# A change to a kernel

A Trainium2 kernel in raw Bass. Each change is traced through the code before it is run; then its result is given, and at the end why.

## The inputs

From the reference program:

~~~python
D_MODEL = 1024
BATCH = 1
SEQ = 256
DEPTH = 1
DEC_BATCH = 1
DEC_SEQ = 64
PAST_LEN = 256
CHUNK = 64
EPS = 1e-6
GDN_HEADS = 4
GDN_DK = 128
GDN_DV = 128
CONV_W = 4
GDN_QK = GDN_HEADS * GDN_DK
GDN_VW = GDN_HEADS * GDN_DV
CONV_DIM = 2 * GDN_QK + GDN_VW
MLA_HEADS = 4
Q_RANK = 384
KV_RANK = 256
NOPE_DIM = 128
ROPE_DIM = 64
V_DIM = 128
QK_DIM = NOPE_DIM + ROPE_DIM
ROPE_THETA = 10000.0
Q_BLOCK = 128
MIX_WIDTH = GDN_VW + MLA_HEADS * V_DIM
IN_WIDTH = CONV_DIM + GDN_VW + 2 * GDN_HEADS + Q_RANK + KV_RANK + ROPE_DIM
N_MEM = 256
MEM_HEADS = 4
MEM_HEAD_DIM = 128
N_EXPERTS = 32
TOP_K = 4
D_FF = D_MODEL
SWIGLU_ALPHA = 1.702
SWIGLU_LIMIT = 7.0
MOE_BLOCK = 128
kernel_name = 'hybrid_gdn_mla_memxattn_moe_stream_step'
F32 = jnp.float32
~~~

The reference program's inputs, by name, type and shape:

~~~text
x_prompt: float32 [1, 256, 1024]
x_sample: float32 [1, 64, 1024]
cache_kv_latent: float32 [1, 1, 256, 256]
cache_k_rope: float32 [1, 1, 256, 64]
state_gdn: float32 [1, 1, 4, 128, 128]
state_conv: float32 [1, 1, 3, 1536]
cache_mem_k: float32 [1, 1, 256, 4, 128]
cache_mem_v: float32 [1, 1, 256, 4, 128]
mem_prompt: float32 [1, 256, 1024]
norm_mix: float32 [1, 1024]
w_in: float32 [1, 1024, 2760]
conv_w: float32 [1, 4, 1536]
a_log: float32 [1, 4]
dt_bias: float32 [1, 4]
gdn_norm: float32 [1, 128]
q_a_norm: float32 [1, 384]
w_qb: float32 [1, 384, 768]
kv_a_norm: float32 [1, 256]
w_kvb: float32 [1, 256, 1024]
q_norm: float32 [1, 192]
k_nope_norm: float32 [1, 128]
k_rope_norm: float32 [1, 64]
w_out: float32 [1, 1024, 1024]
norm_mem: float32 [1, 1024]
mem_norm: float32 [1, 1024]
w_mq: float32 [1, 1024, 512]
w_mk: float32 [1, 1024, 512]
w_mv: float32 [1, 1024, 512]
mq_norm: float32 [1, 128]
mk_norm: float32 [1, 128]
w_mo: float32 [1, 512, 1024]
norm_ffn: float32 [1, 1024]
w_router: float32 [1, 1024, 32]
b_router: float32 [1, 32]
w_gu: float32 [1, 32, 1024, 2048]
b_gu: float32 [1, 32, 2048]
w_down: float32 [1, 32, 1024, 1024]
b_down: float32 [1, 32, 1024]
~~~

## The kernel

This version passes the check below. Parts that the changes do not touch are left out, as marked.

~~~python
from contextlib import ExitStack
import numpy as np
import concourse.bass as bass
from concourse import mybir
F32 = mybir.dt.float32
BF16 = mybir.dt.bfloat16
I32 = mybir.dt.int32
ALU = mybir.AluOpType
ACT = mybir.ActivationFunctionType
AX = mybir.AxisListType.X
P = 128
D = 1024
KD = D // P
SEQ, DEC, PAST = 256, 64, 256
T = SEQ + DEC
TB = (T + P - 1) // P
CH = 64
NC = T // CH
CONV_DIM, CW = 1536, 4
NU, NZ = CONV_DIM // P, 4
H, HD = 4, 128
Q_RANK, KV_RANK, ROPE = 384, 256, 64
QK = HD + ROPE
# ... lines 24 to 26 left out
CLW = Q_RANK + KV_RANK + ROPE
NKEY = SEQ + PAST + DEC
# ... lines 29 to 41 left out
def constants():
# ... lines 43 to 53 left out
    half = ROPE // 2
# ... lines 55 to 66 left out
def trunk_kernel(nc, x_prompt, x_sample, cache_kv_latent, cache_k_rope, state_gdn, state_conv, cache_mem_k,
# ... lines 68 to 72 left out
    with ctx:
# ... lines 74 to 76 left out
        def sem(name):
            if name not in sems:
                sems[name] = ctx.enter_context(nc.semaphore(name))
            return sems[name]
        ONCE = {
            "tensor": ["ab_tr", "gcum_mm", "gbc_mm", "sum_mm", "lg_mm", "rank_mm", "cnt_mm", "gt_tr", "start_mm",
                       "list_mm"],
            "scalar": ["beta_ready", "egc_ready", "ebc_ready", "kpe_ev", "gt_ev"],
            "vector": ["upad_ready", "state0", "gb_ready", "sp_abs", "g_ready", "g2_ready", "gcum_ready",
                       "diff_ready", "dec_ready", "qg_ready", "kneg_ready", "kd_ready", "cq_ready", "lat_ready",
                       "kpe_ready", "b3_ready", "mask_ready", "top_ready", "gate_ready", "tot_ready", "hot_ready",
                       "list_ready", "y_final"],
        }
        def mark(name):
            return sem(next(engine for engine in ONCE if name in ONCE[engine]) + "_events")
        def at(name):
            engine = next(engine for engine in ONCE if name in ONCE[engine])
            return sem(engine + "_events"), ONCE[engine].index(name) + 1
# ... lines 95 to 97 left out
        W = sb("weights", 24576)
        V = sb("stream", 8192)
        R = sb("small_weights", 4352)
        X = sb("x", TB * D)
        XS = sb("scaled", TB * D)
        HM = sb("hT", KD * T)
        KV = sb("mem_kv", 4096)
        CO = sb("const", C_N)
        GN = sb("gain_rows", 768)
        GC = sb("gain_cols", 64)
        SM = sb("stats", 480)
        PS = [ctx.enter_context(nc.psum_tensor(f"bank{i}", [P, 512], F32)) for i in range(8)]
# ... lines 110 to 114 left out
        cos = CO[:, C_COS:C_COS + 96].rearrange("p (b f) -> p b f", b=TB)
        sin = CO[:, C_SIN:C_SIN + 96].rearrange("p (b f) -> p b f", b=TB)
        minus_half = CO[:, C_MH:C_MH + 1]
        amask = CO[:, C_AM:C_AM + P]
        g_kva, g_q, g_kr, g_mk = GN[:, 0:256], GN[:, 256:448], GN[:, 448:512], GN[:, 512:640]
# ... lines 120 to 122 left out
        c_qa, c_kn, c_gdn, c_mq = GC[:, 32:35], GC[:, 35:36], GC[:, 36:37], GC[:, 37:38]
# ... lines 124 to 132 left out
        cl = V[:, 5192:5192 + TB * CLW].rearrange("p (b n) -> p b n", b=TB)
# ... lines 134 to 156 left out
        ktok = W[0:CH, 5120:7680].rearrange("p (c n) -> p c n", c=NC)
# ... lines 158 to 167 left out
        cqT = W[:, 15360:16320].rearrange("p (k t) -> p k t", k=3)
        latT = HM[:, 1280:2432].rearrange("p (k t) -> p k t", k=2)
        kT = W[:, 16384:18688].rearrange("p (h t) -> p h t", h=H)
        vk = W[:, 18688:21248].rearrange("p (b n) -> p b n", b=5)
        qTn = W[:, 21248:22528].rearrange("p (h t) -> p h t", h=H)
        qTr = W[0:ROPE, 22528:23808].rearrange("p (h t) -> p h t", h=H)
        kpeT = W[0:ROPE, 23808:24384]
        gstate = X[:, 0:1024].rearrange("p (s n) -> p s n", s=2)
        qraw = X[:, 1024:1792]
        lat_past = X[:, 1792:2304].rearrange("p (b n) -> p b n", b=2)
        kpe_past = X[:, 2304:2432].rearrange("p (b n) -> p b n", b=2)
        otok = X[0:CH, 2432:2944]
        vnew = XS[0:CH, 2560:3072]
        gb = SM[0:CH, 160:200].rearrange("p (c n) -> p c n", c=NC)
        gts = SM[0:CH, 200:220]
        beta = SM[0:CH, 220:240]
# ... lines 184 to 187 left out
        t20b = SM[0:CH, 320:340]
        eal = SM[0:CH, 340:344]
        st = SM[:, 344:364]
        ssq = SM[:, 364:376]
        eglast = SM[:, 380:400]
# ... lines 193 to 203 stand in the diff
        cs_out = XS[0:3, :].rearrange("p (s n) -> p s n", s=2)
        wmq_sb = W[:, 16384:20480].rearrange("p (k n) -> p k n", k=KD)
        wmo_sb = W[:, 20480:24576].rearrange("p (k n) -> p k n", k=4)
        gu_sb = W[:, 0:16384].rearrange("p (k n) -> p k n", k=KD)
        dn_sb = W[:, 16384:24576].rearrange("p (k n) -> p k n", k=KD)
# ... lines 209 to 247 left out
        def bcast(ap, shape, *axes):
            for a in axes:
                ap = ap.unsqueeze(a)
# ... lines 251 to 257 stand in the diff
            for b in range(TB):
                rows = P if b < 2 else DEC
                qs = slice(b * P, b * P + rows)
                ks = slice(0, (b + 1) * P) if b < 2 else slice(SEQ, NKEY)
                vs = [vk[:, i, h * P:(h + 1) * P] for i in range(b + 1)] if b < 2 else \
                    [vk[:, 2, h * P:(h + 1) * P], vk[:, 3, h * P:(h + 1) * P], vk[0:DEC, 4, h * P:(h + 1) * P]]
                mla_units.append((rows, [(qTn[:, h, qs], kT[:, h, ks]), (qTr[:, h, qs], kpeT[:, ks])],
                                  ks.stop - ks.start, b < 2, vs, hT[:, H + h, qs]))
# ... lines 266 to 271 stand in the diff
        def _(sp):
            def load(dst, src, name):
                sp.dma_start(dst, src).then_inc(sem(name), 16)
            def k_major(w, k0, k1):
                return w[k0 * P:k1 * P, :].rearrange("(k p) n -> p k n", p=P)
            def b_major(a):
# ... lines 278 to 283 stand in the diff
            load(x3[:, 0:2, :], b_major(x_prompt[0]), "ld_x")
            load(x3[0:DEC, 2, :], x_sample[0], "ld_x")
            for n in range(2):
                load(w_in_sb[:, 4 * n:4 * n + 4, :], k_major(w_in[0], 4 * n, 4 * n + 4), f"ld_win{n}")
            load(wqb_sb, k_major(w_qb[0], 0, 3), "ld_wq")
# ... lines 289 to 297 left out
            sp.dma_start(b_major(p_mk[0, 0].rearrange("t h d -> t (h d)")), mk_out).then_inc(sem("st_mk"), 16)
            sp.wait_ge(sem("mv_ready"), 2)
            sp.dma_start(b_major(p_mv[0, 0].rearrange("t h d -> t (h d)")), vm_p).then_inc(sem("st_out"), 16)
            sp.wait_ge(sem("state_new"), 4)
            sp.dma_start(p_s[0, 0].rearrange("h k v -> k h v"), gstate[:, 0, :].rearrange("p (h v) -> p h v", h=H))\
              .then_inc(sem("st_state"), 16)
            sp.wait_ge(sem("state_new"), 5)
            sp.dma_start(s_s[0, 0].rearrange("h k v -> k h v"), gstate[:, 1, :].rearrange("p (h v) -> p h v", h=H))\
              .then_inc(sem("st_state"), 16)
            sp.wait_ge(*at("lat_ready"))
            sp.dma_start(b_major(p_lat[0, 0]), cl[:, 0:2, 384:640]).then_inc(sem("st_lat"), 16)
            sp.dma_start(s_lat[0, 0], cl[0:DEC, 2, 384:640]).then_inc(sem("st_lat"), 16)
            sp.wait_ge(*at("kpe_ready"))
            sp.dma_start(b_major(p_kpe[0, 0]), cl[:, 0:2, 640:704]).then_inc(sem("st_lat"), 16)
            sp.dma_start(s_kpe[0, 0], cl[0:DEC, 2, 640:704]).then_inc(sem("st_lat"), 16)
            sp.wait_ge(sem("gdn_mix"), NC)
            sp.wait_ge(sem("st_lat"), 64)
            sp.wait_ge(sem("cl_tr"), 7)
# ... lines 316 to 361 left out
            for j in range(NC):
                dst = yp[0, j * CH:(j + 1) * CH, :] if j < SEQ // CH else ys[0]
                for half in range(2):
                    sp.dma_start(dst[:, 512 * half:512 * half + 512], yacc[64 * half:64 * half + 64, j, :])\
                      .then_inc(sem("st_out"), 16)
            for name, n in (("st_state", 2), ("st_lat", 4), ("st_conv", 2), ("st_mk", 1), ("st_out", 1 + 2 * NC)):
# ... lines 368 to 374 stand in the diff
                done[0] += 1
                pool.tensor_tensor(tile, tile, minus_half[0:tile.shape[0], :].broadcast_to(list(tile.shape)), ALU.pow).then_inc(sem("root_ready"), 1)
            def head_roots(n, rows, heads):
                for _ in range(n):
                    root(st[0:rows, 0:heads])
            root(st[:, 0:2])
# ... lines 381 to 395 stand in the diff
            def run(out, in_, func=ACT.Copy, **kw):
                return act.activation(out, in_, func, **kw)
            act.dma_start(conv7[0:3, :], state_conv[0, 0]).then_inc(sem("ld_rows"), 16)
            act.dma_start(conv7[3:7, :], conv_w[0]).then_inc(sem("ld_rows"), 16)
            for src, r0, nr in ((norm_mix, 0, 8), (norm_mem, 8, 8), (mem_norm, 16, 8), (norm_ffn, 24, 8),
                                (q_a_norm, 32, 3), (k_nope_norm, 35, 1), (gdn_norm, 36, 1), (mq_norm, 37, 1)):
                act.dma_start(g_rows[r0:r0 + nr, :], src[0].rearrange("(k p) -> k p", p=P)).then_inc(sem("ld_rows"), 16)
            for src, c0, n in ((kv_a_norm, 0, 256), (q_norm, 256, 192), (k_rope_norm, 448, 64), (mk_norm, 512, 128),
                               (b_router, 640, 32), (dt_bias, 672, 4), (a_log, 676, 4)):
                act.dma_start(GN[:, c0:c0 + n], src.broadcast_to([P, n])).then_inc(sem("ld_gn"), 16)
            def squares(src, b, col, junk, tag):
                run(junk, src[:, b, :], ACT.Square, accum_out=ssq[:, col:col + 1]).then_inc(sem(tag), 1)
# ... lines 408 to 450 left out
            for f in range(NU + NZ + 3):
                if f <= NU + NZ:
                    act.wait_ge(sem("u_mm"), f + 1)
                    src = PS[2 + f % 3]
# ... lines 455 to 464 left out
            for n in range(2 * TB):
                b, half = n // 2, n % 2
# ... lines 467 to 469 left out
                run(cl[0:rows, b, c0:c1], PS[n % 2][0:rows, 0:c1 - c0]).then_inc(sem("cl_ev"), 1)
            act.wait_ge(*at("gb_ready"))
            run(beta.rearrange("p (c h) -> p c h", c=NC), gb[:, :, H:2 * H], ACT.Sigmoid).then_inc(mark("beta_ready"), 1)
# ... lines 473 to 475 left out
            run(t20b, t20b, ACT.Exp, scale=-1.0).then_inc(sem("sp_act"), 1)
# ... lines 477 to 479 left out
            run(egc, gcum, ACT.Exp).then_inc(mark("egc_ready"), 1)
# ... lines 481 to 483 left out
            m.then_inc(mark("ebc_ready"), 1)
            act.wait_ge(*at("diff_ready"))
# ... lines 486 to 488 left out
            run(sq8[:, :, 0:SEQ], upad[:, 0:8, 0:SEQ], ACT.Square).then_inc(sem("sq_ready"), 1)
            run(sq8[:, :, SEQ:T], upad[:, 0:8, SEQ + 3:SEQ + 3 + DEC], ACT.Square).then_inc(sem("sq_ready"), 1)
            act.wait_ge(sem("rows_tr"), NORM["x"] + KD)
            for n in range(2 * NC):
                c = n // 2
                act.wait_ge(sem("kv_tr"), n + 1)
                run((vtok if n % 2 else ktok)[:, c, :], PS[3 + n % 4][0:CH, :]).then_inc(sem("kv_ev"), 1)
# ... lines 496 to 499 left out
            act.wait_ge(*at("qg_ready"))
# ... lines 501 to 507 left out
            for c in range(NC):
# ... lines 509 to 553 stand in the diff
                        rows, terms, nkeys, masked, vs, out = units[n]
# ... lines 555 to 557 left out
                        run(prob[0:rows, n % 2, 0:nkeys], PS[n % 2][0:rows, 0:nkeys], ACT.Exp, scale=scale,
# ... lines 559 to 584 left out
            for k in range(KD):
                feature_major(k, (6, 7), "x2n", hT, None, c_mem, T)
            act.wait_ge(sem("rows_tr"), NORM["x2n"] + KD)
# ... lines 588 to 593 stand in the diff
                act.wait_ge(sem("qmT_tr"), b + 1)
                run(qmT[:, :, b * P:b * P + rows], PS[4 + b % 2][:, :].rearrange("p (h t) -> p h t", h=H)[:, :, 0:rows],
                    scale=c_mq).then_inc(sem("qmT_ev"), 1)
            attention("mem", mem_units, HD ** -0.5)
# ... lines 598 to 602 left out
            act.wait_ge(*at("top_ready"))
# ... lines 604 to 607 left out
            run(gateT, PS[3][0:E, 0:384]).then_inc(mark("gt_ev"), 1)
            for b in range(TB):
                run(xparts[:, b, 0, :], xs3[:, b, :]).then_inc(sem("part0"), 1)
            def turn(it):
                act.wait_ge(sem("gt_ready"), it + 1)
                run(sig_sb, gt_sb, ACT.Sigmoid, scale=ALPHA).then_inc(sem("sig_ready"), 1)
# ... lines 614 to 625 left out
        def _(pe):
            def mm(out, lhsT, rhs, start=True, stop=True):
                return pe.matmul(out, lhsT, rhs, start=start, stop=stop)
            def tr(out, in_):
                return pe.transpose(out, in_, ident[0:in_.shape[0], 0:in_.shape[0]])
# ... lines 631 to 638 left out
            pe.wait_ge(sem("ld_rows"), 160)
# ... lines 640 to 683 left out
            for n in range(2 * TB):
                b, half = n // 2, n % 2
# ... lines 686 to 688 left out
                    pe.wait_ge(sem("cl_ev"), n - 1)
# ... lines 690 to 703 left out
            pe.wait_ge(sem("cl_ev"), 2 * TB)
# ... lines 705 to 724 left out
            for n in range(2 * NC):
# ... lines 726 to 728 left out
                for h in range(H):
                    src = qkn[:, H + h, c * CH:(c + 1) * CH] if not isv else \
# ... lines 731 to 769 left out
            pe.wait_ge(*at("kneg_ready"))
            for c in range(NC):
                for h in range(H):
                    i = 4 * c + h
                    m = mm(PS[c // 2][:, 256 * (c % 2) + h * CH:256 * (c % 2) + (h + 1) * CH],
                           kneg[:, c, h * P:(h + 1) * P], TT2[:, i, 1, :])
                m.then_inc(sem("w_mm"), 1)
# ... lines 777 to 783 stand in the diff
                    pe.wait_ge(sem("state_new"), c)
                else:
                    pe.wait_ge(*at("state0"))
                for h in range(H):
                    hs, i = slice(h * P, (h + 1) * P), 4 * c + h
# ... lines 789 to 875 stand in the diff
                        rows, terms, nkeys, masked, vs, out = units[n]
                        if n >= 2:
                            pe.wait_ge(sem("att_ex"), ATT[tag] + n - 1)
                        for t, (q, k) in enumerate(terms):
# ... lines 880 to 891 left out
                    if n >= 2:
# ... lines 893 to 897 left out
                        for t, v in enumerate(vs):
                            kr = v.shape[0]
                            m = mm(PS[4 + u][:, 0:rows], v, probT[0:kr, u, t * P:t * P + rows], t == 0, t == len(vs) - 1)
# ... lines 901 to 906 stand in the diff
                s, q = n // 3, n % 3
# ... lines 908 to 912 left out
            def project(tag, lhs, w, nk, loads, banks):
                for n in range(2 * TB):
                    b, half = n // 2, n % 2
# ... lines 916 to 936 left out
            for b in range(TB):
                rows = P if b < 2 else DEC
                pe.wait_ge(sem("qm_ready"), b + 1)
# ... lines 940 to 973 left out
            for n in range(2 * TB):
                b, half = n // 2, n % 2
# ... lines 976 to 1053 left out
        def _(dve):
            steps = [0]
            def link(ins):
                steps[0] += 1
                ins.then_inc(sem("dve_step"), 1)
                dve.wait_ge(sem("dve_step"), steps[0])
            def tt(out, a, b, op):
                return dve.tensor_tensor(out, a, b, op)
# ... lines 1062 to 1070 left out
            def rstd(dst, sums, n):
                rooted(ts(dst, sums, 1.0 / n, EPS, ALU.mult, ALU.add))
            def head_norm(x, sq, rows, heads, width, gain=None):
                s = st[0:rows, 0:heads]
                link(tt(sq, x, x, ALU.mult))
                link(dve.tensor_reduce(s, sq, AX, ALU.add))
                rstd(s, s, width)
                last = tt(x, x, bcast(s, [rows, heads, width], 2), ALU.mult)
                if gain is not None:
# ... lines 1080 to 1085 stand in the diff
                tt(t[0], x1, c, ALU.mult)
                tt(t[1], x2, s, ALU.mult)
                tt(t[2], x2, c, ALU.mult)
                link(tt(t[3], x1, s, ALU.mult))
                tt(x1, t[0], t[1], ALU.subtract)
                return tt(x2, t[2], t[3], ALU.add)
# ... lines 1092 to 1095 left out
            for b in range(2):
                ts(mem3[:, b, :], mem3[:, b, :], st[:, b:b + 1]).then_inc(sem("mem_scaled"), 1)
# ... lines 1098 to 1114 left out
            dve.tensor_copy(upad[:, :, 3 + SEQ:6 + SEQ], convw[:, :, 0:3]).then_inc(mark("upad_ready"), 1)
            dve.wait_ge(*at("upad_ready"))
            dve.wait_ge(sem("x_scaled"), TB)
            dve.memset(gstate[:, 0, :], 0.0).then_inc(mark("state0"), 1)
# ... lines 1119 to 1151 left out
            for n, w in enumerate((8, 8, 4)):
                src = PS[n][0:CH, 0:CH * w].rearrange("p (n i) -> p n i", i=CH)
# ... lines 1154 to 1156 left out
            ts(decT, decT, 0.0, None, ALU.min).then_inc(mark("diff_ready"), 1)
            dve.tensor_copy(eglast, ebc[:, :, CH - 1])
            dve.wait_ge(sem("dec_exp"), 2)
            tt(decT, decT, bcast(u64, full, 1), ALU.mult).then_inc(mark("dec_ready"), 1)
# ... lines 1161 to 1170 left out
            dve.wait_ge(*at("dec_ready"))
# ... lines 1172 to 1174 left out
            for c in range(NC):
                cs = slice(4 * c, 4 * c + 4)
                dve.wait_ge(sem("kq_mm"), c + 1)
                src = PS[c % 3][0:CH, :].rearrange("p (h a i) -> p h a i", h=H, a=2)
                tt(KQ[:, cs, :], src[:, :, 0, :], decT[:, cs, :], ALU.mult)
                tt(MT[:, cs, :], src[:, :, 1, :], decT[:, cs, :], ALU.mult).then_inc(sem("kq_ev"), 1)
# ... lines 1181 to 1186 left out
            def level_mask(l):
                tt(cmasks[l % 2], MT, bcast(lvl_masks[:, l, :], full, 1), ALU.mult).then_inc(sem("cm_ready"), 1)
            level_mask(1)
            dve.wait_ge(sem("kq_mm"), NC)
            q4 = qkn[:, 0:H, :].rearrange("p h (c i) -> p h c i", c=NC)
            e4 = ebc.rearrange("p (c h) i -> p h c i", c=NC)
# ... lines 1193 to 1203 stand in the diff
                        dve.wait_ge(sem("t0_ev"), NC)
                    elif c == 0:
# ... lines 1206 to 1211 left out
            for c in range(NC):
                k4 = ktok[:, c, :].rearrange("p (h d) -> p h d", h=H)
                m = tt(kneg[:, c, :].rearrange("p (h d) -> p h d", h=H), k4,
                       bcast(egc[:, 4 * c:4 * c + 4], [CH, H, HD], 2), ALU.mult)
            link(m)
            ts(kneg, kneg, -1.0).then_inc(mark("kneg_ready"), 1)
            for c in range(NC):
# ... lines 1219 to 1277 stand in the diff
                        rows, terms, nkeys, masked, vs, out = units[n]
                        dve.wait_ge(sem("att_s"), ATT[tag] + n + 1)
# ... lines 1280 to 1286 left out
                        ts(a, a, -scale).then_inc(sem("att_mx"), 1)
# ... lines 1288 to 1300 left out
            def add_rows(tag, banks):
                for n in range(2 * TB):
                    b, half = n // 2, n % 2
# ... lines 1304 to 1306 left out
                    tt(xx, xx, PS[banks[n % len(banks)]][0:rows, :], ALU.add).then_inc(sem("res_add"), 1)
# ... lines 1308 to 1314 left out
            add_rows("x2", (0, 1, 2, 3))
            scale_rows("x2", 5)
# ... lines 1317 to 1324 stand in the diff
            link(dve.tensor_copy(bhi, braw))
            link(tt(braw, braw, bhi, ALU.subtract))
# ... lines 1327 to 1330 left out
            dve.tensor_copy(b3[64:96, :], braw[64:96, :]).then_inc(mark("b3_ready"), 1)
# ... lines 1332 to 1353 left out
            dve.memset(KV[:, 1206:1207], 0.0).then_inc(mark("mask_ready"), 1)
            dve.memset(KV[:, 1207:1208], 0.0).then_inc(mark("top_ready"), 1)
# ... lines 1356 to 1371 left out
            dve.tensor_reduce(tot, flags, AX, ALU.add).then_inc(mark("tot_ready"), 1)
            for n in range(2 * TB):
                b, half = n // 2, n % 2
# ... lines 1375 to 1406 left out
            def rows_back(it, g):
                dve.wait_ge(sem("slots_tr"), g + 1)
                src = PS[5][:, 0:TB * 64].bitcast(BF16)[:, 0:T].rearrange("p (j t) -> p j t", j=NC)
# ... lines 1410 to 1477 left out
~~~

## The check

Each version is built for the chip and then run in the instruction-level simulator with its race detector on. The run must end, and the outputs must be finite and agree with the reference within bounds. A version can fail by a data race, a semaphore race, a deadlock, NaN or inf, wrong values, a read of memory that it has not written, or a refusal by the build. The simulator fills memory that was never written with NaN and refuses most reads of bytes that still belong to an earlier tile. The race detector takes semaphore waits and drains, with what follows from them, as order. Queue order serves between TensorE's matmuls and transposes, except in the row-tile case below; on another engine it does not order a compute instruction's write after an earlier compute instruction's read, whatever the distance. It also counts as data races, when nothing orders them, two engines on one PSUM bank and 32-partition quadrant, reads included; two matmuls from different row tiles of one tiling mode into one bank and quadrant; and two Pool instructions in which different Q7 cores both read or both write the same 16 partitions, the cores being counted from each operand's start partition. A wait on an engine's compute instruction covers its earlier compute instructions. Most reads of SBUF or PSUM bytes last written under another tensor's name are refused, padding included.

## Change 1, to the kernel above

~~~diff
--- before.py
+++ after.py
@@ -193,11 +193,10 @@
         amx = SM[:, 400:402]
         asum = SM[:, 402:404]
         arec = SM[:, 404:406]
+        head_ss = SM[:, 432:480].rearrange("p (n h) -> p n h", h=H)
         qk_ss = SM[:, 408:432]
         prob = R[:, 0:640].rearrange("p (u n) -> p u n", u=2)
         probT = R[:, 640:1024 + 384].rearrange("p (u n) -> p u n", u=2)
-        nrm_tmp = XS[:, 0:1024]
-        qtmp = R[:, 2304:3072]
         om = HM[:, 0:1280].rearrange("p (h t) -> p h t", h=H)
         qmraw = XS[:, 1024:1536]
         qmT = R[:, 1408:2688].rearrange("p (h t) -> p h t", h=H)
@@ -251,7 +250,7 @@
             return ap.broadcast_to(shape)
         def pieces(f):
             return [(upad[:, f, 0:SEQ], 0, SEQ), (upad[:, f, SEQ + 3:SEQ + 3 + DEC], SEQ, DEC)]
-        kraw = X[:, 1024:1536]
+        kraws = [X[:, 1024:1536], W[:, 1792:2304]]
         cmasks = [W[0:CH, 1280 * i:1280 * i + 1280].rearrange("p (n i) -> p n i", n=NP_) for i in range(2)]
         mla_units, mem_units = [], []
         for h in range(H):
@@ -266,6 +265,13 @@
                 km, vm = (km_p, vm_p) if b < 2 else (km_s, vm_s)
                 mem_units.append((rows, [(qmT[:, h, qs], km[:, h, :])], NMEM, False,
                                   [vm[:, i, h * P:(h + 1) * P] for i in range(2)], om[:, h, qs]))
+        MIX = [("a", 0), ("lat", 0), ("b", 0), ("q", 0), ("a", 1), ("out", 0), ("b", 1), ("q_norm", 0), ("q", 1),
+               ("a", 2), ("out", 1), ("b", 2), ("q_norm", 1), ("q", 2), ("a", 3), ("out", 2), ("b", 3),
+               ("q_norm", 2), ("k", 0), ("a", 4), ("out", 3), ("b", 4), ("k", 1), ("k_norm", 0), ("k", 2),
+               ("out", 4), ("k_norm", 1), ("k", 3), ("k_norm", 2), ("k", 4), ("k_norm", 3), ("k_norm", 4)]
+        taken_at = [({"b": "out", "q": "q_norm", "k": "k_norm"}[s], i) for s, i in MIX if s in ("b", "q", "k")]
+        used_at = [m for m in MIX if m[0] in ("out", "q_norm", "k_norm")]
+        HEAD_NORMS = [used_at.index(m) for m in taken_at] + [len(used_at) + b for b in range(TB)]
         ROOTS_QK = 5
         block = ctx.enter_context(nc.Block())
         @block.sync
@@ -278,6 +284,7 @@
                 return a.rearrange("(b p) n -> p b n", p=P)
             load(mem3, b_major(mem_prompt[0]), "ld_mem")
             load(CO[:, :], consts, "ld_const")
+            sp.wait_ge(sem("ld_rows"), 160)
             load(wmk_sb, k_major(w_mk[0], 0, KD), "ld_wmk")
             load(kcache, b_major(cache_mem_k[0, 0].rearrange("t h d -> t (h d)")), "ld_kcache")
             load(wmv_sb, k_major(w_mv[0], 0, KD), "ld_wmv")
@@ -368,7 +375,7 @@
                 sp.wait_ge(sem(name), 16 * n)
         @block.gpsimd
         def _(pool):
-            done = [0]
+            done, taken = [0], 0
             pool.wait_ge(sem("ld_const"), 16)
             def root(tile):
                 pool.wait_ge(sem("var_ready"), done[0] + 1)
@@ -381,15 +388,16 @@
             root(ssq[:, 0:3])
             head_roots(2, P, H)
             root(qk_ss)
-            head_roots(NC, CH, H)
-            head_roots(3, P, TB)
-            for rows in (P, P, DEC):
-                head_roots(1, rows, H)
-            for rows in (P, P, P, P, DEC):
-                head_roots(1, rows, H)
+            for n in range(3):
+                root(st[:, 0:TB])
+            for step, i in [s for s in MIX if s[0] in ("out", "q_norm", "k_norm")]:
+                rows = CH if step == "out" else (DEC if (step, i) in (("q_norm", 2), ("k_norm", 4)) else P)
+                root(head_ss[0:rows, HEAD_NORMS.index(taken) % 12, :])
+                taken += 1
             root(ssq[:, 5:8])
             for rows in (P, P, DEC):
-                head_roots(1, rows, H)
+                root(head_ss[0:rows, HEAD_NORMS.index(taken) % 12, :])
+                taken += 1
             root(ssq[:, 8:11])
         @block.scalar
         def _(act):
@@ -509,45 +517,80 @@
                 act.wait_ge(sem("w_mm"), min(c | 1, NC - 1) + 1)
                 run(wT[:, 4 * c:4 * c + 4, :], PS[c // 2][:, 256 * (c % 2):256 * (c % 2) + 256]
                     .rearrange("p (h i) -> p h i", h=H)).then_inc(sem("w_ev"), 1)
-            for c in range(NC):
+            events = [0]
+            def head_squares(srcs, rows, width, junk):
+                n = events[0]
+                if n:
+                    act.wait_ge(sem("act_step"), n)
+                for h, src in enumerate(srcs):
+                    m = run(junk[0:rows, width * h:width * (h + 1)], src, ACT.Square,
+                            accum_out=head_ss[0:rows, n % 12, h:h + 1])
+                m.then_inc(sem("act_step"), 1)
+                events[0] += 1
+            def scan_b(c):
                 act.wait_ge(sem("o_mm"), c + 1)
+                head_squares([PS[4][0:CH, h * P:(h + 1) * P] for h in range(H)], CH, HD, W[:, 512:1280])
                 if c:
                     act.wait_ge(sem("o_tr"), c)
                 run(otok, PS[4][0:CH, :]).then_inc(sem("o_copy"), 1)
-            for k in range(3):
-                act.wait_ge(sem("cl_tr"), k + 1)
-                run(cqT[:, k, :], PS[k % 2][:, 0:T], scale=c_qa[:, k:k + 1]).then_inc(sem("cq_ev"), 1)
-            for k in range(2):
-                act.wait_ge(sem("cl_tr"), 4 + k)
-                run(latT[:, k, 0:SEQ], PS[0][:, 0:SEQ])
-                run(latT[:, k, SEQ:NKEY], PS[1][:, 0:PAST + DEC]).then_inc(sem("lat_ev"), 1)
-            act.wait_ge(sem("cl_tr"), 7)
-            run(kpeT[:, 0:SEQ], PS[0][0:ROPE, 0:SEQ])
-            run(kpeT[:, SEQ:NKEY], PS[1][0:ROPE, 0:PAST + DEC]).then_inc(mark("kpe_ev"), 1)
-            act.wait_ge(sem("st_mk"), 16)
-            for b in range(TB):
-                rows = P if b < 2 else DEC
-                act.wait_ge(sem("q_mmla"), b + 1)
+            def latents():
+                for k in range(3):
+                    act.wait_ge(sem("cl_tr"), k + 1)
+                    run(cqT[:, k, :], PS[k % 2][:, 0:T], scale=c_qa[:, k:k + 1]).then_inc(sem("cq_ev"), 1)
+                for k in range(2):
+                    act.wait_ge(sem("cl_tr"), 4 + k)
+                    run(latT[:, k, 0:SEQ], PS[0][:, 0:SEQ])
+                    run(latT[:, k, SEQ:NKEY], PS[1][:, 0:PAST + DEC]).then_inc(sem("lat_ev"), 1)
+                act.wait_ge(sem("cl_tr"), 7)
+                run(kpeT[:, 0:SEQ], PS[2][0:ROPE, 0:SEQ])
+                run(kpeT[:, SEQ + PAST:NKEY], PS[2][0:ROPE, SEQ:T])
+                run(kpeT[:, SEQ:SEQ + PAST], PS[0][0:ROPE, 0:PAST]).then_inc(mark("kpe_ev"), 1)
+            def q_project(b):
+                rows = P if b < 2 else DEC
+                act.wait_ge(sem("q_proj"), b + 1)
+                head_squares([PS[h // 2][0:rows, QK * (h % 2):QK * (h % 2) + QK] for h in range(H)], rows, QK, W[:, 512:1280])
                 if b:
                     act.wait_ge(sem("qT_tr"), b)
+                else:
+                    act.wait_ge(sem("st_mk"), 16)
                 for half in range(2):
-                    m = run(qraw[0:rows, 384 * half:384 * half + 384], PS[2 + half][0:rows, 0:384])
+                    m = run(qraw[0:rows, 384 * half:384 * half + 384], PS[half][0:rows, 0:384])
                 m.then_inc(sem("q_ev"), 1)
+            def q_feature_major(b):
+                rows = P if b < 2 else DEC
                 act.wait_ge(sem("qT_tr"), b + 1)
-                run(qTn[:, :, b * P:b * P + rows], PS[4][:, :].rearrange("p (h t) -> p h t", h=H)[:, :, 0:rows])
-                run(qTr[:, :, b * P:b * P + rows], PS[5][0:ROPE, :].rearrange("p (h t) -> p h t", h=H)[:, :, 0:rows])\
+                run(qTn[:, :, b * P:b * P + rows], PS[2][:, :].rearrange("p (h t) -> p h t", h=H)[:, :, 0:rows])
+                run(qTr[:, :, b * P:b * P + rows], PS[7][0:ROPE, :].rearrange("p (h t) -> p h t", h=H)[:, :, 0:rows])\
                     .then_inc(sem("qT_ev"), 1)
-            for kb in range(5):
+            def kv_project(kb):
                 rows = P if kb < 4 else DEC
                 act.wait_ge(sem("kvl_mm"), 2 * kb + 1)
-                if kb:
-                    act.wait_ge(sem("kT_tr"), kb)
-                run(kraw[0:rows, :], PS[0][0:rows, :]).then_inc(sem("k_raw"), 1)
+                head_squares([PS[0][0:rows, h * P:(h + 1) * P] for h in range(H)], rows, HD, W[:, 512:1280])
+                if kb >= 2:
+                    act.wait_ge(sem("kT_tr"), kb - 1)
+                elif kb == 0:
+                    act.wait_ge(sem("qT_tr"), TB)
+                run(kraws[kb % 2][0:rows, :], PS[0][0:rows, :]).then_inc(sem("k_raw"), 1)
                 act.wait_ge(sem("kvl_mm"), 2 * kb + 2)
                 run(vk[0:rows, kb, :], PS[1][0:rows, :]).then_inc(sem("v_raw"), 1)
+            def k_feature_major(kb):
+                rows = P if kb < 4 else DEC
                 act.wait_ge(sem("kT_tr"), kb + 1)
-                run(kT[:, :, kb * P:kb * P + rows], PS[6][:, :].rearrange("p (h t) -> p h t", h=H)[:, :, 0:rows],
+                run(kT[:, :, kb * P:kb * P + rows], PS[2][:, :].rearrange("p (h t) -> p h t", h=H)[:, :, 0:rows],
                     scale=c_kn).then_inc(sem("kT_ev"), 1)
+            for step, i in MIX:
+                if step == "b":
+                    scan_b(i)
+                elif step == "lat":
+                    latents()
+                elif step == "q":
+                    q_project(i)
+                elif step == "q_norm":
+                    q_feature_major(i)
+                elif step == "k":
+                    kv_project(i)
+                elif step == "k_norm":
+                    k_feature_major(i)
             def attention(tag, units, scale):
                 for n in range(len(units) + 1):
                     if n < len(units):
@@ -588,6 +631,7 @@
             for b in range(TB):
                 rows = P if b < 2 else DEC
                 act.wait_ge(sem("qm_mm"), b + 1)
+                head_squares([PS[b][0:rows, h * P:(h + 1) * P] for h in range(H)], rows, HD, XS[:, 0:512])
                 if b:
                     act.wait_ge(sem("qmT_tr"), b)
                 run(qmraw[0:rows, :], PS[b][0:rows, :]).then_inc(sem("qm_ev"), 1)
@@ -777,7 +821,7 @@
             pe.wait_ge(sem("ld_state"), 16)
             pe.wait_ge(*at("qg_ready"))
             pe.wait_ge(*at("kd_ready"))
-            for c in range(NC):
+            def scan_a(c):
                 s = 0 if c < 4 else 1
                 pe.wait_ge(sem("w_ev"), c + 1)
                 if c:
@@ -789,87 +833,115 @@
                     mm(PS[3][0:CH, hs], TT2[:, i, 1, :], vtok[:, c, hs], True, False)
                     m = mm(PS[3][0:CH, hs], wT[:, i, :], gstate[:, s, hs], False, True)
                 m.then_inc(sem("vn_mm"), 1)
+            def scan_b(c):
+                s = 0 if c < 4 else 1
                 pe.wait_ge(sem("vn_ready"), c + 1)
                 if c:
                     pe.wait_ge(sem("o_copy"), c)
                 for h in range(H):
                     hs, i = slice(h * P, (h + 1) * P), 4 * c + h
-                    m = mm(PS[5][:, hs], ktok[:, c, hs], vnew[:, hs])
-                m.then_inc(sem("ds_mm"), 1)
-                for h in range(H):
-                    hs, i = slice(h * P, (h + 1) * P), 4 * c + h
+                    mm(PS[5][:, hs], ktok[:, c, hs], vnew[:, hs])
                     mm(PS[4][0:CH, hs], qkn[:, h, c * CH:(c + 1) * CH], gstate[:, s, hs], True, False)
                     m = mm(PS[4][0:CH, hs], KQ[:, i, :], vnew[:, hs], False, True)
                 m.then_inc(sem("o_mm"), 1)
+            def scan_out(c):
                 pe.wait_ge(sem("o_norm"), c + 1)
+                if c:
+                    pe.wait_ge(sem("gdn_mix"), c)
                 for h in range(H):
                     m = tr(PS[6][:, h * CH:(h + 1) * CH], otok[:, h * P:(h + 1) * P])
                 m.then_inc(sem("o_tr"), 1)
-            pe.wait_ge(*at("cq_ready"))
-            pe.wait_ge(sem("w_ev"), NC)
-            for k in range(3):
-                if k >= 2:
-                    pe.wait_ge(sem("cq_ev"), k - 1)
-                for b in range(TB):
-                    m = tr(PS[k % 2][:, b * P:(b + 1) * P], cl[:, b, k * P:(k + 1) * P])
-                m.then_inc(sem("cl_tr"), 1)
-            pe.wait_ge(sem("cq_ev"), 3)
-            pe.wait_ge(*at("lat_ready"))
-            pe.wait_ge(sem("ld_past"), 32)
-            for k in range(2):
-                cs = slice(384 + k * P, 384 + (k + 1) * P)
-                if k:
-                    pe.wait_ge(sem("lat_ev"), 1)
+            def latents():
+                pe.wait_ge(*at("cq_ready"))
+                pe.wait_ge(sem("w_ev"), NC)
+                for k in range(3):
+                    if k >= 2:
+                        pe.wait_ge(sem("cq_ev"), k - 1)
+                    for b in range(TB):
+                        m = tr(PS[k % 2][:, b * P:(b + 1) * P], cl[:, b, k * P:(k + 1) * P])
+                    m.then_inc(sem("cl_tr"), 1)
+                pe.wait_ge(sem("cq_ev"), 3)
+                pe.wait_ge(*at("lat_ready"))
+                pe.wait_ge(sem("ld_past"), 32)
+                for k in range(2):
+                    cs = slice(384 + k * P, 384 + (k + 1) * P)
+                    if k:
+                        pe.wait_ge(sem("lat_ev"), 1)
+                    for b in range(2):
+                        tr(PS[0][:, b * P:(b + 1) * P], cl[:, b, cs])
+                    for b in range(2):
+                        tr(PS[1][:, b * P:(b + 1) * P], lat_past[:, b, k * P:(k + 1) * P])
+                    tr(PS[1][:, 256:320], cl[0:DEC, 2, cs]).then_inc(sem("cl_tr"), 1)
+                pe.wait_ge(*at("kpe_ready"))
                 for b in range(2):
-                    tr(PS[0][:, b * P:(b + 1) * P], cl[:, b, cs])
+                    tr(PS[2][0:ROPE, b * P:(b + 1) * P], cl[:, b, 640:704])
+                tr(PS[2][0:ROPE, 256:320], cl[0:DEC, 2, 640:704])
+                pe.wait_ge(sem("lat_ev"), 2)
                 for b in range(2):
-                    tr(PS[1][:, b * P:(b + 1) * P], lat_past[:, b, k * P:(k + 1) * P])
-                tr(PS[1][:, 256:320], cl[0:DEC, 2, cs]).then_inc(sem("cl_tr"), 1)
-            pe.wait_ge(*at("kpe_ready"))
-            pe.wait_ge(sem("lat_ev"), 2)
-            for b in range(2):
-                tr(PS[0][0:ROPE, b * P:(b + 1) * P], cl[:, b, 640:704])
-            for b in range(2):
-                tr(PS[1][0:ROPE, b * P:(b + 1) * P], kpe_past[:, b, :])
-            tr(PS[1][0:ROPE, 256:320], cl[0:DEC, 2, 640:704]).then_inc(sem("cl_tr"), 2)
-            pe.wait_ge(sem("ld_wq"), 32)
-            pe.wait_ge(sem("gdn_mix"), NC)
-            for b in range(TB):
+                    m = tr(PS[0][0:ROPE, b * P:(b + 1) * P], kpe_past[:, b, :])
+                m.then_inc(sem("cl_tr"), 2)
+            def q_project(b):
                 rows = P if b < 2 else DEC
                 if b:
                     pe.wait_ge(sem("q_ev"), b)
+                else:
+                    pe.wait_ge(sem("ld_wq"), 32)
+                    pe.wait_ge(*at("kpe_ev"))
                 for half in range(2):
                     for k in range(3):
-                        m = mm(PS[2 + half][0:rows, 0:384], cqT[:, k, b * P:b * P + rows],
+                        m = mm(PS[half][0:rows, 0:384], cqT[:, k, b * P:b * P + rows],
                                wqb_sb[:, k, 384 * half:384 * half + 384], k == 0, k == 2)
-                m.then_inc(sem("q_mmla"), 1)
+                m.then_inc(sem("q_proj"), 1)
+            def q_feature_major(b):
+                rows = P if b < 2 else DEC
                 pe.wait_ge(sem("q_ready"), b + 1)
                 if b:
                     pe.wait_ge(sem("qT_ev"), b)
                 for h in range(H):
-                    tr(PS[4][:, h * P:h * P + rows], qraw[0:rows, h * QK:h * QK + P])
+                    tr(PS[2][:, h * P:h * P + rows], qraw[0:rows, h * QK:h * QK + P])
                 for h in range(H):
-                    m = tr(PS[5][0:ROPE, h * P:h * P + rows], qraw[0:rows, h * QK + P:(h + 1) * QK])
+                    m = tr(PS[7][0:ROPE, h * P:h * P + rows], qraw[0:rows, h * QK + P:(h + 1) * QK])
                 m.then_inc(sem("qT_tr"), 1)
-            pe.wait_ge(*at("kpe_ev"))
-            pe.wait_ge(sem("qT_ev"), TB)
             wk4 = wkvb_sb.rearrange("p k (h n) -> p k h n", h=H)
-            for kb in range(5):
+            def kv_project(kb):
                 rows = P if kb < 4 else DEC
                 if kb:
                     pe.wait_ge(sem("k_raw"), kb)
                     pe.wait_ge(sem("v_raw"), kb)
+                else:
+                    pe.wait_ge(sem("q_ev"), TB)
                 for part in range(2):
                     for k in range(2):
                         m = mm(PS[part][0:rows, :].rearrange("p (h n) -> p h n", h=H),
                                latT[:, k, kb * P:kb * P + rows], wk4[:, k, :, part * P:(part + 1) * P], k == 0, k == 1)
                     m.then_inc(sem("kvl_mm"), 1)
+            def k_feature_major(kb):
+                rows = P if kb < 4 else DEC
                 pe.wait_ge(sem("k_norm"), kb + 1)
                 if kb:
                     pe.wait_ge(sem("kT_ev"), kb)
+                else:
+                    pe.wait_ge(sem("qT_ev"), TB)
                 for h in range(H):
-                    m = tr(PS[6][:, h * P:h * P + rows], kraw[0:rows, h * P:(h + 1) * P])
+                    m = tr(PS[2][:, h * P:h * P + rows], kraws[kb % 2][0:rows, h * P:(h + 1) * P])
                 m.then_inc(sem("kT_tr"), 1)
+            for step, i in MIX:
+                if step == "a":
+                    scan_a(i)
+                elif step == "b":
+                    scan_b(i)
+                elif step == "out":
+                    scan_out(i)
+                elif step == "lat":
+                    latents()
+                elif step == "q":
+                    q_project(i)
+                elif step == "q_norm":
+                    q_feature_major(i)
+                elif step == "k":
+                    kv_project(i)
+                else:
+                    k_feature_major(i)
             def attention(tag, units):
                 for n in range(len(units) + 2):
                     if n < len(units):
@@ -901,6 +973,8 @@
                         m.then_inc(sem("att_pv"), 1)
             pe.wait_ge(sem("kT_ev"), 5)
             pe.wait_ge(sem("v_raw"), 5)
+            pe.wait_ge(sem("state_new"), NC)
+            pe.wait_ge(sem("gdn_mix"), NC)
             attention("mla", mla_units)
             pe.wait_ge(sem("att_o"), ATT["mem"])
             for n in range(6):
@@ -1080,6 +1154,17 @@
                     link(last)
                     last = tt(x, x, bcast(gain, [rows, heads, width], 1), ALU.mult)
                 return last
+            scaled = [0]
+            def scale_heads(x, rows, width, gain=None):
+                n = HEAD_NORMS.index(scaled[0])
+                scaled[0] += 1
+                s = head_ss[0:rows, n % 12, :]
+                rstd(s, s, width)
+                last = tt(x, x, bcast(s, [rows, H, width], 2), ALU.mult)
+                if gain is not None:
+                    link(last)
+                    last = tt(x, x, bcast(gain, [rows, H, width], 1), ALU.mult)
+                return last
             def rope(x, c, s, t):
                 h = ROPE // 2
                 x1, x2 = x[:, :, 0:h], x[:, :, h:ROPE]
@@ -1193,11 +1278,26 @@
             for h in range(H):
                 m = tt(q4[:, h], q4[:, h], e4[:, h], ALU.mult)
             m.then_inc(mark("qg_ready"), 1)
+            def latent_norm(l):
+                sq = HM[:, 0:1152].rearrange("p (b n) -> p b n", b=TB)
+                if l == 1:
+                    dve.wait_ge(sem("cl_ev"), 2 * TB)
+                    head_norm(cl[:, :, 0:384], sq, P, TB, Q_RANK).then_inc(mark("cq_ready"), 1)
+                    dve.wait_ge(*at("cq_ready"))
+                elif l == 2:
+                    head_norm(cl[:, :, 384:640], sq[:, :, 0:256], P, TB, KV_RANK, g_kva).then_inc(mark("lat_ready"), 1)
+                    dve.wait_ge(*at("lat_ready"))
+                else:
+                    link(head_norm(cl[:, :, 640:704], sq[:, :, 0:64], P, TB, ROPE, g_kr))
+                    t = [HM[:, 1152 + 96 * i:1152 + 96 * i + 96].rearrange("p (n f) -> p n f", n=TB) for i in range(4)]
+                    rope(cl[:, :, 640:704], cos, sin, t).then_inc(mark("kpe_ready"), 1)
             for l in range(1, len(LEVELS)):
                 if l + 1 < len(LEVELS):
                     if l > 1:
                         dve.wait_ge(sem("p_mm"), NC * (l - 1))
                     level_mask(l + 1)
+                if l <= 3:
+                    latent_norm(l)
                 for c in range(NC):
                     dve.wait_ge(sem("q_mm"), NC * (l - 1) + c + 1)
                     if c == 0 and l == 1:
@@ -1219,59 +1319,59 @@
                 k4 = ktok[:, c, :].rearrange("p (h d) -> p h d", h=H)
                 m = tt(k4, k4, bcast(kds[:, 4 * c:4 * c + 4], [CH, H, HD], 2), ALU.mult)
             m.then_inc(mark("kd_ready"), 1)
-            for c in range(NC):
-                s = 0 if c < 4 else 1
-                ps = slice(4 * c, 4 * c + 4)
+            def temps(tile, rows, n):
+                return [tile[0:rows, 128 * i:128 * i + 32 * n].rearrange("p (n f) -> p n f", n=n) for i in range(4)]
+            def scan_a(c):
                 dve.wait_ge(sem("vn_mm"), c + 1)
                 if c:
                     dve.wait_ge(sem("o_mm"), c)
                 tt(vnew.rearrange("p (h d) -> p h d", h=H), PS[3][0:CH, :].rearrange("p (h d) -> p h d", h=H),
-                   bcast(beta[:, ps], [CH, H, HD], 2), ALU.mult).then_inc(sem("vn_ready"), 1)
-                dve.wait_ge(sem("ds_mm"), c + 1)
+                   bcast(beta[:, 4 * c:4 * c + 4], [CH, H, HD], 2), ALU.mult).then_inc(sem("vn_ready"), 1)
+            def scan_b(c):
+                s = 0 if c < 4 else 1
                 dve.wait_ge(sem("o_mm"), c + 1)
                 if s:
                     dve.wait_ge(sem("ld_state"), 16)
-                g4 = gstate[:, s, :].rearrange("p (h d) -> p h d", h=H)
                 if c:
                     dve.wait_ge(sem("state_new"), c)
-                link(tt(g4, g4, bcast(eglast[:, ps], [P, H, HD], 2), ALU.mult))
-                tt(gstate[:, s, :], gstate[:, s, :], PS[5][:, :], ALU.add).then_inc(sem("state_new"), 1)
+                for h in range(H):
+                    g = gstate[:, s, h * P:(h + 1) * P]
+                    m = dve.scalar_tensor_tensor(g, g, eglast[:, 4 * c + h:4 * c + h + 1], PS[5][:, h * P:(h + 1) * P],
+                                                 ALU.mult, ALU.add)
+                m.then_inc(sem("state_new"), 1)
+            def scan_out(c):
                 dve.wait_ge(sem("o_copy"), c + 1)
-                if c == 0:
-                    dve.wait_ge(sem("w_mm"), NC)
-                head_norm(otok.rearrange("p (h d) -> p h d", h=H), W[0:CH, 0:512].rearrange("p (h d) -> p h d", h=H),
-                          CH, H, HD).then_inc(sem("o_norm"), 1)
+                scale_heads(otok.rearrange("p (h d) -> p h d", h=H), CH, HD).then_inc(sem("o_norm"), 1)
                 dve.wait_ge(sem("o_tr"), c + 1)
                 dve.scalar_tensor_tensor(hT[:, 0:H, c * CH:(c + 1) * CH],
                                          PS[6][:, 0:256].rearrange("p (h t) -> p h t", h=H), c_gdn,
                                          ztile[:, :, c * CH:(c + 1) * CH], ALU.mult, ALU.mult)\
                     .then_inc(sem("gdn_mix"), 1)
-            dve.wait_ge(sem("cl_ev"), 2 * TB)
-            sq = XS[:, 0:1152].rearrange("p (b n) -> p b n", b=TB)
-            head_norm(cl[:, :, 0:384], sq, P, TB, Q_RANK).then_inc(mark("cq_ready"), 1)
-            dve.wait_ge(*at("cq_ready"))
-            head_norm(cl[:, :, 384:640], sq[:, :, 0:256], P, TB, KV_RANK, g_kva).then_inc(mark("lat_ready"), 1)
-            dve.wait_ge(*at("lat_ready"))
-            link(head_norm(cl[:, :, 640:704], sq[:, :, 0:64], P, TB, ROPE, g_kr))
-            def temps(rows, n):
-                return [XS[0:rows, 1152 + 128 * i:1152 + 128 * i + 32 * n].rearrange("p (n f) -> p n f", n=n)
-                        for i in range(4)]
-            rope(cl[:, :, 640:704], cos, sin, temps(P, TB)).then_inc(mark("kpe_ready"), 1)
-            dve.wait_ge(*at("kpe_ready"))
-            for b in range(TB):
+            def q_norm(b):
                 rows = P if b < 2 else DEC
                 dve.wait_ge(sem("q_ev"), b + 1)
                 q4 = qraw[0:rows, :].rearrange("p (h n) -> p h n", h=H)
-                link(head_norm(q4, XS[0:rows, 0:768].rearrange("p (h n) -> p h n", h=H), rows, H, QK, g_q[0:rows, :]))
+                link(scale_heads(q4, rows, QK, g_q[0:rows, :]))
                 tab = [bcast(t[0:rows, b, :], [rows, H, 32], 1) for t in (cos, sin)]
-                rope(q4[:, :, P:QK], tab[0], tab[1], temps(rows, H)).then_inc(sem("q_ready"), 1)
+                rope(q4[:, :, P:QK], tab[0], tab[1], temps(W[:, 1280:1792], rows, H)).then_inc(sem("q_ready"), 1)
                 dve.wait_ge(sem("q_ready"), b + 1)
-            for kb in range(5):
+            def k_norm(kb):
                 rows = P if kb < 4 else DEC
                 dve.wait_ge(sem("k_raw"), kb + 1)
-                head_norm(kraw[0:rows, :].rearrange("p (h n) -> p h n", h=H),
-                          XS[0:rows, 0:512].rearrange("p (h n) -> p h n", h=H), rows, H, HD).then_inc(sem("k_norm"), 1)
-                dve.wait_ge(sem("k_norm"), kb + 1)
+                scale_heads(kraws[kb % 2][0:rows, :].rearrange("p (h n) -> p h n", h=H), rows, HD)\
+                    .then_inc(sem("k_norm"), 1)
+            dve.wait_ge(sem("w_mm"), NC)
+            for step, i in MIX:
+                if step == "a":
+                    scan_a(i)
+                elif step == "b":
+                    scan_b(i)
+                elif step == "out":
+                    scan_out(i)
+                elif step == "q_norm":
+                    q_norm(i)
+                elif step == "k_norm":
+                    k_norm(i)
             def attention(tag, units, scale):
                 for n in range(len(units) + 2):
                     if n < len(units):
@@ -1317,8 +1417,7 @@
             for b in range(TB):
                 rows = P if b < 2 else DEC
                 dve.wait_ge(sem("qm_ev"), b + 1)
-                head_norm(qmraw[0:rows, :].rearrange("p (h n) -> p h n", h=H),
-                          XS[0:rows, 0:512].rearrange("p (h n) -> p h n", h=H), rows, H, HD).then_inc(sem("qm_ready"), 1)
+                scale_heads(qmraw[0:rows, :].rearrange("p (h n) -> p h n", h=H), rows, HD).then_inc(sem("qm_ready"), 1)
                 dve.wait_ge(sem("qm_ready"), b + 1)
             attention("mem", mem_units, HD ** -0.5)
             dve.wait_ge(sem("ld_bias"), 64)
~~~

### Trace

**Step 1. The diff, hunk by hunk.**
- Views: adds `head_ss = SM[:, 432:480]`, twelve slots of four columns; drops `nrm_tmp` and `qtmp`.
- `kraws` becomes two buffers, X[:, 1024:1536] and W[:, 1792:2304].
- `MIX` gives one step order for three engines; `HEAD_NORMS` maps sum-of-squares events to their uses.
- Sync: a wait on `ld_rows` at 160 before the `wmk_sb` load.
- Pool: the root order becomes three `st[:, 0:TB]`, then `head_ss` slots in MIX order, then the memory-query slots.
- Scalar: `head_squares` (semaphore `act_step`, junk in W[:, 512:1280]) and step functions; the roped key is evacuated from banks 2 and 0.
- Tensor: the same step functions; `ds_mm` goes, `q_mmla` becomes `q_proj`; banks 0, 1, 2 and 7 serve the q and k work.
- Tensor, before attention: waits on `state_new` and `gdn_mix`.
- Vector: `scale_heads`; `latent_norm(l)` called inside the level loop; scan, q and k steps by MIX; fused state update.
- Vector, memory queries: `scale_heads` in place of `head_norm`.

**Step 2. Slots of `head_ss`.** Do producer and consumer agree on a slot?
The Scalar order of b, q and k steps is b0, q0, b1, q1, b2, q2, b3, k0, b4, k1, k2, k3, k4: events 0 to 12. The uses run out0, out1, q_norm0, out2, q_norm1, out3, q_norm2, out4, k_norm0 to k_norm4.
Event 0 maps to use 0, event 1 (q0) to use 2, event 2 (b1) to use 1. `HEAD_NORMS.index(1)` is therefore 2, the slot that b1 wrote. The last, event 12, is k4 and maps to use 12.
Event 12 reuses slot 0. Its earlier reader is out0 on Vector, followed by `o_norm`, then Tensor's `o_tr`, which Scalar awaits in `scan_b(1)` through `act.wait_ge(sem("o_tr"), c)`. The reuse is ordered. Whether left-out views share SM[:, 432:480] is not printed.

**Step 3. The Sync wait.** Could 160 be out of reach?
Scalar issues two `conv7` loads and eight `g_rows` loads on `ld_rows`: 10 × 16 = 160. They are its first printed instructions, with no wait in front of them. The wait can be met.

**Step 4. Pool roots.** Does the order of variances match?
After `root(qk_ss)` come three `st[:, 0:TB]`. Vector's next variances are the three `head_norm` calls with P rows and TB heads in `latent_norm(1)`, `(2)` and `(3)`, before any scan step. The orders agree, since Vector's level loop stands ahead of its MIX loop.

**Step 5. The moved marks.** `latent_norm` marks `cq_ready`, `lat_ready` and `kpe_ready`. What values do their waits ask for?
`at` returns `sem(engine + "_events"), ONCE[engine].index(name) + 1`, and `mark` yields the same shared semaphore, raised by 1 for each name. A wait is therefore right only while the marks are issued in list order.
The vector list numbers: upad_ready 1, state0 2, gb_ready 3, sp_abs 4, g_ready 5, g2_ready 6, gcum_ready 7, diff_ready 8, dec_ready 9, qg_ready 10, kneg_ready 11, kd_ready 12, cq_ready 13, lat_ready 14, kpe_ready 15.
No hunk touches `ONCE`.

In the old program order, `kneg_ready` and `kd_ready` came before the scan, and the three latent marks after it. Old counts at those marks were 11, 12, 13, 14 and 15, matching the list.

In the new order, `m.then_inc(mark("qg_ready"), 1)` stands just above `def latent_norm`, and the count there is 10. The loop `for l in range(1, len(LEVELS))` comes next. The printed `ts(kneg, kneg, -1.0).then_inc(mark("kneg_ready"), 1)` and `m.then_inc(mark("kd_ready"), 1)` stand after that loop.

**Step 6. The first trip, l = 1, on Vector.** `level_mask(2)` goes out if `LEVELS` has more than two entries; it raises `cm_ready`, not `vector_events`. Then `latent_norm(1)` runs:
- `dve.wait_ge(sem("cl_ev"), 2 * TB)` asks for 6. Scalar raises `cl_ev` once for each n in `range(2 * TB)`, before it waits on `gb_ready`, so this is met.
- `head_norm(cl[:, :, 0:384], ...)` exchanges `var_ready` and `root_ready` with Pool, then its last multiply does `.then_inc(mark("cq_ready"), 1)`. `vector_events` goes from 10 to 11.
- `dve.wait_ge(*at("cq_ready"))` asks for 13.

Is there another source for the missing two? The names listed under "vector" between 10 and 13 are `kneg_ready` and `kd_ready`. Both printed marks are Vector instructions later in this same stream. `mark` sends other engines' names to their own semaphores. Vector therefore waits for increments that only Vector can issue after the wait.

A middle trip (l = 2) and the last call (l = 3) are never entered. Had they been, the pattern repeats: `lat_ready` would leave 12 against a wait for 14.

**Step 7. Could an error come ahead of the stop?** The count of 11 already satisfies Tensor's `pe.wait_ge(*at("kneg_ready"))`, although `kneg` has not been written. Can Tensor get there?
Its triangular-inverse levels come between, and Vector's level loop pairs `q_mm` at NC * (l - 1) + c + 1 and `p_mm` with its own per-level work. Vector has stopped before its l = 1 chunk loop, so the level results it evacuates are not produced. Tensor's exact level waits are in left-out lines; on the printed evidence the levels depend on that exchange, and a read of unfinished `kneg` is only a possibility.

The other new early access is the scratch HM[:, 0:1152], written by `latent_norm(1)`. `cl_ev` at 6 covers the latent projections that Tensor issued from `hT`, and a Scalar evacuation covers the matmul it read. Left-out readers of HM cannot be judged. The rope scratch HM[:, 1152:1536], which overlaps `latT`, is not reached.

**Step 8. Remaining places, briefly.** `head_squares` reads PSUM on Scalar, with junk and sums in SBUF; the PSUM page permits Scalar reads. Its chain on `act_step` is met by its own earlier increments.
The fused update `scalar_tensor_tensor(g, g, eglast..., PS[5]...)` has one PSUM tensor input, within the limit that the Trainium skill's PSUM page sets for VectorE. In `latents`, `cl_tr` totals 3 + 2 + 2 = 7, as Scalar and Sync expect.
Sync's wait on `at("lat_ready")` needs 14 and stands behind its wait on `state_new` at 4, which also stays blocked.

**Step 9. Weighing.** The self-wait in step 6 holds on every schedule: 11 reached, 13 required, and the two missing increments queued behind the wait. The early release of `kneg_ready` is a second consequence of the same stale list, but Tensor is expected to stall before using it. The forecast is that the run stops without ending, with Vector held at the `cq_ready` wait.

Verdict before the run: it deadlocks (chance of passing: 3 in 100).

### Result

The version deadlocked.

~~~text
DeadlockException: Deadlock detected!
simulate(): machine quiescent with 17 timeline(s) still parked — deadlock:
  core 0 I-1780: parked on SemWait { wait: SyncWait { sync_type: semaphore, id: 227, ant_name: Some("tt_ev"), wait_mode: sem_ge_imm, wait_value: Some(1), wait_reg: None }, receive_overhead_ns: 12 }
  core 0 I-3681: parked on SemWait { wait: SyncWait { sync_type: semaphore, id: 121, ant_name: Some("vector_events"), wait_mode: sem_ge_imm, wait_value: Some(13), wait_reg: None }, receive_overhead_ns: 11 }
  core 0 I-418: parked on SemWait { wait: SyncWait { sync_type: semaphore, id: 153, ant_name: Some("var_ready"), wait_mode: sem_ge_imm, wait_value: Some(7), wait_reg: None }, receive_overhead_ns: 35 }
[cut]
~~~

## Trying a fix

Steps 5 and 6 found this: I-3681, parked on vector_events at 13, fits the `cq_ready` wait reached at count 11. The repair must put the three latent names between `qg_ready` and `kneg_ready` in `ONCE`, which also mends 14 and 15 and the early `kneg_ready` and `kd_ready` releases.

~~~diff
--- before.py
+++ after.py
@@ -84,6 +84,6 @@
             "scalar": ["beta_ready", "egc_ready", "ebc_ready", "kpe_ev", "gt_ev"],
             "vector": ["upad_ready", "state0", "gb_ready", "sp_abs", "g_ready", "g2_ready", "gcum_ready",
-                       "diff_ready", "dec_ready", "qg_ready", "kneg_ready", "kd_ready", "cq_ready", "lat_ready",
-                       "kpe_ready", "b3_ready", "mask_ready", "top_ready", "gate_ready", "tot_ready", "hot_ready",
+                       "diff_ready", "dec_ready", "qg_ready", "cq_ready", "lat_ready", "kpe_ready",
+                       "kneg_ready", "kd_ready", "b3_ready", "mask_ready", "top_ready", "gate_ready", "tot_ready", "hot_ready",
                        "list_ready", "y_final"],
         }
~~~

The list now matches the issue order: `cq_ready` 11, `lat_ready` 12, `kpe_ready` 13, `kneg_ready` 14, `kd_ready` 15, and every later name keeps its number. Both waits inside `latent_norm` are then met by their own marks. The remaining risk is a second fault that the stop hid, such as a left-out reader of the HM scratch, a left-out view over `head_ss`, or a bank race in the interleaved steps. The printed waits cover these steps, so a pass is more likely. Chance of passing: 80 in 100.

The patched version passed the check.

The run confirms that `ONCE` in issue order clears the stop and that nothing it hid fails this check; the patched version was not run on a chip. The patch cures the fault: each latent wait is now met by its own mark. It adds no wait and gives up no part of the change. The run had all five renumbered names together, so it does not test the early releases of `kneg_ready` and `kd_ready` alone.

## Why change 1 failed

The rule comes from the code: `at` turns a name's position in `ONCE` into a value of one semaphore per engine, so each wait is right only if the marks are issued in list order. Before the change they were, because the latent norms stood after the scan. A chip would hang too: the Trainium skill's page on debugging hangs gives unsatisfiable semaphore waits as a cause (not run).

The trace in hindsight. Steps 5 and 6 decided it, and they hold. Pool's parked `var_ready` wait at 7 bears them out: in its printed order the sixth root serves `latent_norm(1)` and the seventh `latent_norm(2)`, so Vector stopped between the two.

Step 2 is false in "The uses run out0, out1, q_norm0, out2". By `MIX` the uses run out0, q_norm0, out1, q_norm1, out2, q_norm2, out3, k_norm0, out4, k_norm1 to k_norm4. Event 1 is therefore use 1, not "use 2", event 2 is use 2, and "`HEAD_NORMS.index(1)` is therefore 2" should be 1. Each of the 13 events maps to the use of its own number; the slots still agree.

Step 7's early release of `kneg_ready` at 11 is gone in the patched version, where its value is 14. Its account of Tensor's stall rested on left-out lines. The messages show a parked `tt_ev` wait, but the line that makes it is not printed, so this account stays unconfirmed. The `head_ss` and HM overlap doubts are settled for the check by the pass.

To carry over. When marks share one counting semaphore per engine and a wait's value is a name's place in a list, recount the list whenever a block holding a mark moves past another mark on that engine.
